# A change to a kernel

A Trainium2 kernel in raw Bass. Each change is traced through the code before it is run; then its result is given, and at the end why.

## The inputs

From the reference program:

~~~python
D_MODEL = 1024
BATCH = 1
SEQ = 1024
DEPTH = 1
DEC_BATCH = 1
DEC_SEQ = 64
PAST_LEN = 128
CHUNK = 64
SB_HEADS = 8
SB_HEAD_DIM = 128
SB_WIDTH = SB_HEADS * SB_HEAD_DIM
Q_BLOCK = 128
HG_HEADS = 8
HG_KEY_DIM = 128
HG_VAL_DIM = 128
HG_KEY_WIDTH = HG_HEADS * HG_KEY_DIM
HG_VAL_WIDTH = HG_HEADS * HG_VAL_DIM
HG_BLOCK = CHUNK // 4
LB_FLOOR = 1e-30
N_EXPERTS = 64
TOP_K = 8
N_GROUPS = 8
TOPK_GROUPS = 4
D_EXPERT = 256
D_SHARED = 256
ROUTE_SCALE = 2.5
EXPERT_BLOCK = 128
NEG_BIG = -1e9
ALPHA = (2 * DEPTH) ** 0.25
BETA = (8 * DEPTH) ** -0.25
LN_EPS = 1e-5
RMS_EPS = 1e-6
IN_SPLITS = (SB_WIDTH, SB_WIDTH, SB_WIDTH, HG_KEY_WIDTH, HG_KEY_WIDTH, HG_VAL_WIDTH, HG_VAL_WIDTH, D_MODEL, D_MODEL)
IN_WIDTH = sum(IN_SPLITS)
kernel_name = "stickbreak_hgrn2_moe_deepnorm_stream"
F32 = jnp.float32
_drawn_inputs = setup_inputs
def setup_inputs(seed: int = 0) -> dict:
    key = jax.random.key(seed)
    ks = jax.random.split(key, 24)
    def nrm(k, shape, scale):
        return jax.random.normal(k, shape, F32) * scale
    col_scale = jnp.asarray(np.concatenate(
        [np.full((s,), BETA if i in (2, 5) else 1.0, np.float32) for i, s in enumerate(IN_SPLITS)]))
    return {
        "x_prompt": nrm(ks[0], (BATCH, SEQ, D_MODEL), 1.0),
        "x_sample": nrm(ks[1], (DEC_BATCH, DEC_SEQ, D_MODEL), 1.0),
        "cache_sb_k": nrm(ks[2], (DEPTH, DEC_BATCH, PAST_LEN, SB_HEADS, SB_HEAD_DIM), 1.0),
        "cache_sb_v": nrm(ks[3], (DEPTH, DEC_BATCH, PAST_LEN, SB_HEADS, SB_HEAD_DIM), BETA),
        "state_hgrn": nrm(ks[4], (DEPTH, DEC_BATCH, HG_HEADS, HG_KEY_DIM, HG_VAL_DIM), 0.5),
        "ln_in_g": 1.0 + nrm(ks[5], (D_MODEL,), 0.02),
        "ln_in_b": nrm(ks[6], (D_MODEL,), 0.02),
        "w_in": nrm(ks[7], (DEPTH, D_MODEL, IN_WIDTH), D_MODEL ** -0.5) * col_scale,
        "w_out": nrm(ks[8], (DEPTH, SB_WIDTH, D_MODEL), SB_WIDTH ** -0.5 * BETA),
        "hg_norm": 1.0 + nrm(ks[9], (DEPTH, HG_VAL_DIM), 0.02),
        "hg_lb_logits": nrm(ks[10], (DEPTH, HG_KEY_WIDTH), 0.1),
        "ln1_g": 1.0 + nrm(ks[11], (DEPTH, D_MODEL), 0.02),
        "ln1_b": nrm(ks[12], (DEPTH, D_MODEL), 0.02),
        "w_router": nrm(ks[13], (DEPTH, D_MODEL, N_EXPERTS), D_MODEL ** -0.5),
        "router_bias": nrm(ks[14], (DEPTH, N_EXPERTS), 0.01),
        "w_exp_gate": nrm(ks[15], (DEPTH, N_EXPERTS, D_MODEL, D_EXPERT), D_MODEL ** -0.5),
        "w_exp_up": nrm(ks[16], (DEPTH, N_EXPERTS, D_MODEL, D_EXPERT), D_MODEL ** -0.5),
        "w_exp_down": nrm(ks[17], (DEPTH, N_EXPERTS, D_EXPERT, D_MODEL), D_EXPERT ** -0.5 * BETA),
        "w_sh_gate": nrm(ks[18], (DEPTH, D_MODEL, D_SHARED), D_MODEL ** -0.5),
        "w_sh_up": nrm(ks[19], (DEPTH, D_MODEL, D_SHARED), D_MODEL ** -0.5),
        "w_sh_down": nrm(ks[20], (DEPTH, D_SHARED, D_MODEL), D_SHARED ** -0.5 * BETA),
        "ln2_g": 1.0 + nrm(ks[21], (DEPTH, D_MODEL), 0.02),
        "ln2_b": nrm(ks[22], (DEPTH, D_MODEL), 0.02),
    }
def setup_inputs(seed=0):
    import zlib
    import numpy as np
    out = dict(_drawn_inputs(seed))
    spreads = {}
    factors = {'cache_sb_k': 3.578, 'state_hgrn': 8.0, 'hg_norm': 3.02, 'ln2_g': 2.749, 'ln2_b': 2.828}
    for name, (base, spread) in spreads.items():
        noise = np.random.default_rng([zlib.crc32(name.encode()), seed]).standard_normal(out[name].shape)
        drawn = base * np.exp(spread * noise) if base else spread * noise
        out[name] = __import__('jax').numpy.asarray(drawn.astype(out[name].dtype))
    for name, factor in factors.items():
        out[name] = (out[name] * factor).astype(out[name].dtype)
    return out
~~~

## The kernel

This version passes the check below. Parts that the changes do not touch are left out, as marked.

~~~python
from contextlib import ExitStack
import concourse.bass as bass
import numpy as np
from concourse import mybir
F32 = mybir.dt.float32
I32 = mybir.dt.int32
U32 = mybir.dt.uint32
F32R = mybir.dt.float32r
ACT = mybir.ActivationFunctionType
ALU = mybir.AluOpType
AX = mybir.AxisListType
P = 128
D = 1024
KT = D // P
SEQ, DEC, PAST = 1024, 64, 128
T = SEQ + DEC
NT = (T + P - 1) // P
HEADS = 8
NE, NGRP, TOPG, TOPK = 64, 8, 4, 8
EPG = NE // NGRP
FE = 256
ROUTE_SCALE = 2.5
NEG_BIG = -1e9
ALPHA = 2.0 ** 0.25
LN_EPS, RMS_EPS = 1e-5, 1e-6
LB_FLOOR = 1e-30
SCALE = P ** -0.5
LN_SHIFT = 50
LN2 = float(np.log(2.0))
# ... lines 30 to 38 stand in the diff
PLACE_CAP = [next(cap for end, cap in RANK_CAPS if r < end) for r in range(NE)]
LEAST = min(PLACE_CAP)
OVB = max(min(n * -(-(T - LEAST) // P), (T * TOPK - n * (LEAST + 1)) // P + n) for n in range(1, NE + 1)
          if n * (LEAST + 1) <= T * TOPK)
SLOTS = NE * CAP + OVB * P
LEVELS = [1, 2, 4, 8, 16, 32, 64]
NL = len(LEVELS)
CHUNKS = [(0, 368), (368, 368), (736, 352)]
(C_SQ, C_SK, C_SV, C_HQ, C_HF, C_HI, C_HG, C_GS, C_GH) = range(0, 9 * D, D)
def rows(t):
    return P if t < NT - 1 else T - P * (NT - 1)
def absolute(dve, out, x):
    return dve.scalar_tensor_tensor(out=out, in0=x, scalar=-1.0, in1=x, op0=ALU.mult, op1=ALU.max)
class Chain:
    def __init__(self, eng, sem):
        self.eng, self.sem, self.n = eng, sem, 0
    def __call__(self, ins):
        self.n += 1
        ins.then_inc(self.sem, 1)
        self.eng.wait_ge(self.sem, self.n)
class Phase:
    def __init__(self, nc, names, software_dma=()):
        self.nc, self.stack = nc, ExitStack()
        self.sems = [self.stack.enter_context(nc.semaphore(n)) for n in names.split()]
        self.queued = [self.sems[names.split().index(n)] for n in software_dma]
# ... lines 64 to 95 left out
def build(nc, a, o):
    ctx = ExitStack()
    with ctx:
        def sb(name, shape, dt=F32):
            return ctx.enter_context(nc.sbuf_tensor(name, shape, dt))
# ... lines 101 to 109 left out
        before = sb("before", [P, P])
# ... lines 111 to 116 left out
        dest_d = dram("dest_d", [P, NT, TOPK], U32)
        picks_d = dram("picks_d", [P, NT, TOPK], U32)
        pairs_d = dram("pairs_d", [P, NT * TOPK * 2], U32)
        step_d, limit_d = dram("step_d", [P, NE]), dram("limit_d", [P, NE])
        def first_experts(stack, suffix):
            return [stack.enter_context(nc.sbuf_tensor(n + suffix, shape, dt)) for n, shape, dt in (
                ("wg", [P, 2, KT, FE], F32), ("wu", [P, 2, KT, FE], F32), ("wd", [P, 2, 2, D], F32), ("xg", [P, 2, GROUPS, D // 4], F32),
                ("tab", [P, NE, 2], U32), ("tabw", [P, NE, 2], F32), ("tb", [NE, CAP, 2], U32), ("tbf", [NE, CAP], F32),
# ... lines 125 to 140 left out
        with Phase(nc, " ".join((SHARED_SEMAPHORES, BRIDGE_SEMAPHORES, EXPERT_SEMAPHORES))) as (block, sems):
# ... lines 142 to 148 left out
            bufs = [wg, wu, wd, xg] + [c2.enter_context(nc.sbuf_tensor(n, shape, F32)) for n, shape in (
                ("sl", [P, 2 * CAP]), ("yo", [P, 2, 2, D]))]
# ... lines 151 to 154 left out
def constants(nc, ident, ones, before):
    with Phase(nc, "set_up") as (block, (set_up,)):
        @block.gpsimd
        def _(pool):
# ... lines 159 to 162 left out
            pool.affine_select(out=before[:, :], in_=before[:, :], compare_op=ALU.is_ge, fill=0.0, base=-1,
                               pattern=[[1, P]], channel_multiplier=-1).then_inc(set_up, 1)
            pool.affine_select(out=ident[:, :], in_=ident[:, :], compare_op=ALU.not_equal, fill=1.0, base=0,
                               pattern=[[-1, P]], channel_multiplier=1).then_inc(set_up, 1)
# ... lines 167 to 178 left out
COLUMNS = {"q": C_SQ, "k": C_SK, "v": C_SV, "hq": C_HQ, "hf": C_HF, "hi": C_HI, "hg": C_HG, "gs": C_GS, "gh": C_GH}
PARTS = [(0, 256), (256, 256), (512, 256), (768, 256), (SEQ, DEC)]
# ... lines 181 to 183 left out
def attention_units():
# ... lines 185 to 189 left out
    out.append((3, NT - 1, SEQ, DEC, 0, True, True, False))
    out.append((3, -1, SEQ, DEC, 0, False, False, True))
    return out
class MixerSteps:
    def __init__(self):
        self.list, self.groups, self.last, self.at = [], [], [], {}
# ... lines 196 to 198 left out
        for h in range(HEADS):
# ... lines 200 to 205 left out
            todo = self.three("hg", h) + self.three("gh", h) + self.three("gs", h)
# ... lines 207 to 225 left out
    def next_head(self, h):
        return sum((self.three(k, h) for k in ("hq", "v", "q", "k", "V", "K")), []) + [("X", h, 0)]
# ... lines 228 to 245 left out
def mixer(nc, a, o, xn_d, st, xT, woh, wol, ps, ident, ones, before, trir, cap, masks, lbc, small, mT_d):
    S = MixerSteps()
# ... lines 248 to 251 left out
    base = 4
# ... lines 253 to 256 left out
    with ExitStack() as c:
        def sb(name, shape, dt=F32):
            return c.enter_context(nc.sbuf_tensor(name, shape, dt))
        w = c.enter_context(Weights(nc, "w_mix"))
        qT, kT, rT, bT, kh, tmp, lsa, hg, gh, gs, oT, osbT = (
            sb(n + "_m", [P, T]) for n in "qT kT rT bT kh tmp lsa hg gh gs oT osbT".split())
# ... lines 263 to 279 left out
        with Phase(nc, "arrived0 arrived1 rounded split mm_done act_read dve_read hn_in ck_in cv_in s_in v_out k_out s_out m_out "
# ... lines 281 to 304 left out
            def destination(kind, h, i):
# ... lines 306 to 308 left out
                if kind == "X":
# ... lines 310 to 313 left out
                return {"q": qT, "k": kT, "v": rT, "hf": bT, "hi": rT, "hg": hg, "gh": gh, "gs": gs, "N": rs}[kind][:, c0:c0 + cw]
            def source(n):
# ... lines 316 to 319 left out
                if kind == "X":
                    return ps[:, bank, 0:P]
                return ps[:, bank, 0:CHUNKS[i][1]]
            def room_for(eng, kind, h, seen):
# ... lines 324 to 332 left out
                if kind == "gs":
                    eng.wait_ge(m_out, 16 * h)
            @block.sync
            def _(sp):
# ... lines 337 to 355 left out
                def cache_keys_in(h):
                    if h:
                        sp.wait_ge(mm_done, S.at["X", h - 1, 0] + 1)
# ... lines 359 to 363 left out
                def merged_out(h):
                    sp.wait_ge(merged, h + 1 if h < HEADS - 1 else HEADS - 1 + len(CHUNKS))
                    sp.dma_start(mT_d[:, h, :], gs[:, :]).then_inc(m_out, 16)
# ... lines 367 to 395 left out
                for g in range(2, NG):
                    load(g)
                    h, i = (g - base) // 9, (g - base) % 9
                    if g >= base and i == 3:
# ... lines 400 to 408 left out
                    if g >= base and i == (5 if h + 1 < HEADS else 4) and h:
                        merged_out(h - 1)
                    if g >= base and i == 6 and h + 1 < HEADS:
# ... lines 412 to 427 left out
            def _(pe):
                def fill(span):
                    for n in range(*span):
# ... lines 431 to 450 left out
                        elif kind == "X":
# ... lines 452 to 461 left out
                def attention(h):
                    u0 = NU * h
                    def scores(n):
# ... lines 465 to 474 left out
                        if j < 0:
                            S.wait_evacuated(pe, read, "X", h, 1)
# ... lines 477 to 523 left out
                    for n in range(NU + 1):
                        if n + LEAD < NU:
                            scores(n + LEAD)
                        fill(S.attn[h][n])
# ... lines 528 to 533 left out
                def hgrn(h):
                    def products(cn):
                        j, c0, m, slot, xo = NT * h + cn, cn * P, rows(cn), cn // 2 % 2, cn % 2 * P
# ... lines 537 to 545 left out
                        for i in SLOT_LEVELS[cn // 2]:
                            xs = x[:, slot, i, xo:xo + m]
# ... lines 548 to 553 left out
                        pe.transpose(ps[:m, KE, 0:P], x[:, slot, NL, xo:xo + m], ident[:, :]).then_inc(ke_done, 1)
# ... lines 555 to 577 left out
                    fill(S.hgrn[h][0])
                    products(0)
                    for cn in range(NT):
                        if cn + 1 < NT:
                            products(cn + 1)
                        fill(S.hgrn[h][cn + 1])
# ... lines 584 to 593 left out
                for t in range(NT):
                    turn(t)
                    if t in (3, 4, 6, 7):
                        n = (3, 4, 6, 7).index(t)
                        fill((n, n + 1))
                fill((4, S.pre[1]))
# ... lines 600 to 602 left out
                fill(S.tail)
            @block.scalar
            def _(act):
                seen = set()
                rounded_next = base
# ... lines 608 to 697 left out
                def hgrn(h):
# ... lines 699 to 717 left out
                    act.activation(eb[:, 0:NT - 1], bT[:, P - 1:SEQ:P], ACT.Exp).then_inc(eb_done, 1)
# ... lines 719 to 725 left out
                    for cn in range(NT):
# ... lines 727 to 731 left out
                        if cn == 5:
# ... lines 733 to 735 left out
                            for kind in ("hg", "gh", "gs"):
# ... lines 737 to 739 left out
                            sigmoid(gs[:, :], gs[:, :])
                            log_set()
                        if cn in (3, 7, 8):
                            b, width = cn // 4 * 512 if cn < 8 else SEQ, DEC if cn == 8 else 512
# ... lines 744 to 791 left out
            def _(dve):
# ... lines 793 to 810 left out
                def last_gates():
                    dve.wait_ge(silu_done, 2 * HEADS)
                    dve.wait_ge(sg_done, 4 * HEADS)
                    dve.tensor_tensor(gs[:, :], gs[:, :], osbT[:, :], ALU.mult).then_inc(g_done, 1)
                    dve.tensor_tensor(gh[:, :], gh[:, :], hg[:, :], ALU.mult).then_inc(g_done, 1)
                def last_merge():
# ... lines 817 to 823 left out
                    for i, (c0, cw) in enumerate(CHUNKS):
# ... lines 825 to 829 left out
                        dve.tensor_tensor(gs[:, part], gs[:, part], gh[:, part], ALU.add).then_inc(merged, 1)
# ... lines 831 to 911 left out
                def hgrn(h):
                    def seg(ap, w_, hw, side):
                        return ap[:, 0:w_].rearrange("p (g u) -> p g u", u=2 * hw)[:, :, side * hw:side * hw + hw]
                    def diffs(p):
# ... lines 916 to 924 left out
                        for i in SLOT_LEVELS[p]:
                            hw = LEVELS[i]
                            mid = b.rearrange("p (g u) -> p g u", u=2 * hw)[:, :, hw - 1:hw].to_broadcast([P, cw // (2 * hw), hw])
# ... lines 928 to 932 left out
                        dve.tensor_tensor(x[:, e0, NL, 0:cw].rearrange("p (g u) -> p g u", u=u),
                                          bs[:, :, u - 1:u].to_broadcast([P, cw // u, u]), bs, ALU.subtract).then_inc(diff_done, 1)
                    def scores(cn):
# ... lines 936 to 945 left out
                        dve.tensor_reduce(aT[:m, j % 2, 0:m], pm[:m, j % 2, 0:s, 0:m].rearrange("p l t -> p t l"), AX.X,
# ... lines 947 to 1054 left out
            def _(pool):
                g = 0
                def split_due(done):
                    nonlocal g
                    while g < NG and (g < 2 or S.last[g - 2] <= done):
# ... lines 1060 to 1062 left out
                        if g < base:
                            pool.tensor_copy(w.high[:, g % 2, :, :], w.raw[:, g % 2, :, :]).then_inc(rounded, 1)
                            pool.wait_ge(rounded, g + 1)
                        else:
                            pool.wait_ge(high_ready, g - base + 1)
                        split_low(pool, w.low[:, g % 2, :, :], w.raw[:, g % 2, :, :], w.high[:, g % 2, :, :]).then_inc(split, 1)
                        g += 1
                def merge(h, i):
# ... lines 1071 to 1082 left out
                    if i == 2:
                        pool.wait_ge(u_raw, 3 * h + 3)
                        pool.tensor_tensor(gs[:, :], gs[:, :], gh[:, :], ALU.add).then_inc(merged, 1)
# ... lines 1086 to 1102 left out
                def hgrn(h):
# ... lines 1104 to 1124 left out
                    for cn in range(NT):
# ... lines 1126 to 1135 left out
                        if cn == 7:
# ... lines 1137 to 1142 left out
                            pool.tensor_tensor(gs[:, :], gs[:, :], osbT[:, :], ALU.mult).then_inc(g_done, 1)
# ... lines 1144 to 1150 left out
                def keep(ap, at, pattern, cm):
                    nonlocal n
                    pool.affine_select(out=ap, in_=ap, compare_op=ALU.is_ge, fill=0.0, base=at, pattern=pattern,
                                       channel_multiplier=cm).then_inc(built, 1)
# ... lines 1155 to 1180 left out
                    hgrn(h)
SHARED_SEMAPHORES = "kept yo0 yo1 xi0 xi1 stored0 stored1 y_left y_right x_clear tab_s early_in"
BRIDGE_SEMAPHORES = ("r_in par_in m_in0 m_in1 x_in0 x_in1 m_high m_low mm_done sum_done dve_s var_ready root_ready scaled y_ready t_done h_copied "
                     "r_done s_done chosen_done routed pos_done slot_read dest_done sent filled w_in g_done u_done sl_done h_done d_done pooled "
                     "cnt_done ranked ordered planned tb_in tb_f tbT_done")
EXPERT_SEMAPHORES = ("x_g_in0 x_g_in1 x_g_in2 x_u_in0 x_u_in1 x_u_in2 x_d_in0 x_d_in1 x_dh x_dl x_xt_done x_g_done x_u_done x_s_done x_h_s "
                     "x_h_high x_h_done x_d_done x_y_ready x_w_ready x_st0 x_st1 x_h2_clear x_y_merged x_ahead_in")
def bridge(nc, block, both, sems, a, ps, ident, ones, before, st, woh, wol, mT_d, xn_d, h2_d, ys_d, tok_d, plan_d, gates_d, only_d, dest_d,
           picks_d, pairs_d, step_d, limit_d, place, order, early):
    ewg, ewu, ewd, exg, tab, tabw, tb, tbf, twice, tabq = early
    FILL = SLOTS // P
    with ExitStack() as c:
        def sb(name, shape, dt=F32):
            return c.enter_context(nc.sbuf_tensor(name, shape, dt))
        mT = sb("mTo", [P, 2, HEADS, P])
        mh, ml = (sb(n, [P, 2, HEADS, P], F32R) for n in ("mTh", "mTl"))
        gcol, bcol = sb("gcol1", [P, D]), sb("bcol1", [P, D])
        y = sb("y1", [P, 2, D])
        xT = sb("h2T", [P, KT, T])
        wr, rb = sb("wr", [P, KT, NE]), sb("rb", [P, NE])
        wg, wu, wd = sb("swg", [P, KT, FE]), sb("swu", [P, KT, FE]), sb("swd", [P, 2, D])
        hT, sl, ys = sb("shT", [P, 2, T]), sb("ssl", [P, 2, 368]), sb("ys", [P, 2, D])
        gates, chosen = sb("gates", [P, NT, NE]), sb("chosen", [P, NT, NE])
        picks = sb("picks", [P, NT, TOPK], U32)
# ... lines 1205 to 1213 stand in the diff
        pairs = sb("pairs", [P, NT, TOPK, 2], U32)
        dest = sb("dest", [P, NT, TOPK], U32)
        num = sb("num", [P, 4, NE])
        quad, quarter = xT[:NE, 0, 0:GROUPS * P].rearrange("e (g q s) -> e g q s", g=GROUPS, q=4), sb("quarter", [P, 1])
        numi, rowi, rowf = sb("numi", [P, NE], I32), sb("rowi", [P, 1], I32), sb("rowf", [P, 1])
# ... lines 1219 to 1225 stand in the diff
        tie, key, more, fewer, room, limit = (hot[:, k, :] for k in range(6))
        OB, TB, RB, POS, G, U = (0, 1), 2, 4, 5, 6, 7
        NUM, BASE, STEP, _ = (num[:, k, :] for k in range(4))
        gu = [(f, ci) for ci in range(3) for f in range(2)]
        down = [(t, b) for t in range(NT) for b in range(2)]
        kept, yo0, yo1, xi0, _, stored0, stored1, y_left, y_right, x_clear, tab_s, early_in = both
        (r_in, par_in, m_in0, m_in1, x_in0, x_in1, m_high, m_low, mm_done, sum_done, dve_s, var_ready, root_ready,
         scaled, y_ready, t_done, h_copied, r_done, s_done, chosen_done, routed, pos_done, slot_read, dest_done, sent,
         filled, w_in, g_done, u_done, sl_done, h_done, d_done, pooled, cnt_done, ranked, ordered, planned,
         tb_in, tb_f, tbT_done) = sems
        x_in, m_in, stored, y_out = (x_in0, x_in1), (m_in0, m_in1), (stored0, stored1), (yo0, yo1)
        def cols(b):
            return slice(b * 512, (b + 1) * 512)
        @block.sync
        def _(sp):
            def m_load(t):
                m = rows(t)
                if t >= 2:
                    sp.wait_ge(m_low, t - 1)
                sp.dma_start(mT[:, t % 2, :, 0:m], mT_d[:, :, t * P:t * P + m]).then_inc(m_in[t % 2], 16)
            def x_load(t):
                m = rows(t)
                if t >= 2:
                    sp.wait_ge(stored[t % 2], 16 * (t // 2))
# ... lines 1250 to 1252 left out
            x_load(0)
            m_load(1)
            x_load(1)
            sp.dma_start(gcol[:, :], a["ln1_g"][0].partition_broadcast(P)).then_inc(par_in, 16)
            sp.dma_start(bcol[:, :], a["ln1_b"][0].partition_broadcast(P)).then_inc(par_in, 16)
            sp.dma_start(wr[:, :, :], a["w_router"][0].rearrange("(k p) n -> p k n", p=P)).then_inc(r_in, 16)
            sp.dma_start(rb[:, :], a["router_bias"][0].partition_broadcast(P)).then_inc(r_in, 16)
            sp.wait_ge(pooled, 4)
            sp.dma_start(tok_d.rearrange("(p n) o -> p (n o)", p=P), fill[:, :]).then_inc(filled, 16)
            for dst, n in ((wg, "w_sh_gate"), (wu, "w_sh_up"), (wd, "w_sh_down")):
                sp.dma_start(dst[:, :, :], a[n][0].rearrange("(k p) n -> p k n", p=P)).then_inc(w_in, 16)
            for t in range(NT):
                m = rows(t)
                if t + 2 < NT:
                    m_load(t + 2)
                sp.wait_ge(y_ready, t + 1)
                sp.dma_start(h2_d[t * P:t * P + m, :], y[:m, t % 2, :]).then_inc(stored[t % 2], 16)
                if t + 2 < NT:
                    x_load(t + 2)
            sp.wait_ge(mm_done, 2 * NT)
            for e in range(STATIC):
                for raw, n in ((ewg, "w_exp_gate"), (ewu, "w_exp_up")):
                    sp.dma_start(raw[:, e, :, :], a[n][0, e]).then_inc(early_in, 16)
                sp.dma_start(ewd[:, e, :, :], a["w_exp_down"][0, e].rearrange("(k p) n -> p k n", p=P)).then_inc(early_in, 16)
# ... lines 1277 to 1284 stand in the diff
            sp.dma_start(tb[:, :, :].rearrange("e s o -> e (s o)"), tok_d[0:NE * CAP, :].rearrange("(e s) o -> e (s o)", e=NE)) \
                .then_inc(tb_in, 16)
            sp.wait_ge(planned, 1)
            sp.dma_start(plan_d[0:OVB, :], plan[0:OVB, 0:1]).then_inc(kept, 16)
            sp.dma_start(plan_d[OVB:OVB + 1, :], plan[0:1, 1:2]).then_inc(kept, 16)
            sp.dma_start(only_d[:, :], only[0:OVB, :]).then_inc(kept, 16)
            sp.dma_start(step_d[:, :], STEP).then_inc(kept, 16)
            sp.dma_start(limit_d[:, :], limit[:, :]).then_inc(kept, 16)
            sp.wait_ge(early_in, 16 * 3 * STATIC)
            sp.wait_ge(stored[0], 16 * 5)
            sp.wait_ge(stored[1], 16 * 4)
        @block.tensor
        def _(pe):
            def project(t, b):
                m = rows(t)
                if b == 0:
                    pe.wait_ge(m_low, t + 1)
                if t:
                    pe.wait_ge(sum_done, 2 * (t - 1) + b + 1)
                for k in range(HEADS):
                    mm = split_product(pe, ps[:m, OB[b], :], mh[:, t % 2, k, 0:m], ml[:, t % 2, k, 0:m], woh[:, k, cols(b)],
                                       wol[:, k, cols(b)], k == 0, k == HEADS - 1)
                mm.then_inc(mm_done, 1)
            def turn(t):
                m = rows(t)
# ... lines 1310 to 1325 left out
            def positions(t):
# ... lines 1327 to 1330 left out
                mm = pe.matmul(ps[:m, POS, 0:NE], before[:m, :m], chosen[:m, t, :], start=True, stop=t == 0)
# ... lines 1332 to 1334 left out
            def counts():
# ... lines 1336 to 1338 left out
                pe.matmul(ps[:, RB, 0:NE], ones[:DEC, :], chosen[:DEC, t, :], start=False, stop=True)
                pe.matmul(ps[:NE, RB, NE:NE + 1], acc[:, t % 2, :], ones[:, 0:1], start=True, stop=False)
                pe.matmul(ps[:NE, RB, NE:NE + 1], chosen[:DEC, t, :], ones[:DEC, 0:1], start=False, stop=True).then_inc(cnt_done, 1)
# ... lines 1342 to 1421 left out
        def _(dve):
            ch = Chain(dve, dve_s)
            def sums(t):
                m = rows(t)
                stt = st[:m, t % 2, :]
                dve.wait_ge(x_in[t % 2], 16 * (t // 2 + 1))
                for b in range(2):
                    half = y[:m, t % 2, cols(b)]
                    dve.wait_ge(mm_done, 2 * t + b + 1)
                    dve.scalar_tensor_tensor(out=half, in0=half, scalar=ALPHA, in1=ps[:m, OB[b], :], op0=ALU.mult,
                                             op1=ALU.add).then_inc(sum_done, 1)
                    dve.wait_ge(sum_done, 2 * t + b + 1)
                    ch(dve.bn_stats(stt[:, 6 * b:6 * b + 6], half))
                ch(dve.bn_aggr(stt[:, 12:14], stt[:, 0:12]))
                dve.tensor_scalar(stt[:, 14:15], stt[:, 13:14], LN_EPS, None, ALU.add).then_inc(var_ready, 1)
            def scale(t):
                m = rows(t)
                yt, stt = y[:m, t % 2, :], st[:m, t % 2, :]
                dve.wait_ge(root_ready, t + 1)
                ch(dve.reciprocal(stt[:, 16:17], stt[:, 15:16]))
                ch(dve.tensor_scalar(yt, yt, stt[:, 12:13], stt[:, 16:17], ALU.subtract, ALU.mult))
                if t == 0:
                    dve.wait_ge(par_in, 32)
                dve.tensor_tensor(yt, yt, gcol[:m, :], ALU.mult).then_inc(scaled, 1)
# ... lines 1446 to 1473 stand in the diff
                    dve.wait_ge(pos_done, t)
                if t == 0:
                    dve.tensor_copy(acc[:, 1, :], chosen[:, 0, :]).then_inc(chosen_done, 1)
                elif t < NT - 1:
                    dve.wait_ge(chosen_done, t)
                    dve.tensor_tensor(acc[:, (t + 1) % 2, :], acc[:, t % 2, :], chosen[:, t, :], ALU.add).then_inc(chosen_done, 1)
                ch(dve.tensor_tensor(gates[:m, t, :], chosen[:m, t, :], sc, ALU.mult))
                ch(dve.tensor_reduce(tot[:m, 0:1], gates[:m, t, :], AX.X, ALU.add))
                ch(dve.reciprocal(tot[:m, 1:2], tot[:m, 0:1]))
                mm = dve.tensor_scalar(gates[:m, t, :], gates[:m, t, :], tot[:m, 1:2], ROUTE_SCALE, ALU.mult, ALU.mult)
                mm.then_inc(routed, 1)
                dve.wait_ge(routed, t + 1)
            def slots(t):
                m = rows(t)
                dve.wait_ge(pos_done, t + 1)
                pos = ps[:m, POS, 0:NE]
                B = [m, TOPK, NE]
# ... lines 1491 to 1503 stand in the diff
                dve.wait_ge(dest_done, t + 1)
            def hidden(n):
                f, ci = gu[n]
                c0, cw = CHUNKS[ci]
                dve.wait_ge(sl_done, n + 1)
                dve.wait_ge(u_done, n + 1)
                dve.tensor_tensor(hT[:, f, c0:c0 + cw], sl[:, n % 2, 0:cw], ps[:, U, 0:cw], ALU.mult).then_inc(h_done, 1)
            def ranks():
                for out, number in ((tie, NUM), (tie_col, rowf[:, 0:1])):
                    ch(dve.tensor_scalar(out[:, :], number, -1.0, float(STATIC), ALU.mult, ALU.add))
                    ch(dve.tensor_scalar(out[:, :], out[:, :], 0.0, float(NE * 2 * SEQ), ALU.max, ALU.mult))
                    ch(dve.tensor_tensor(out[:, :], out[:, :], number, ALU.subtract))
                dve.wait_ge(cnt_done, 1)
                ch(dve.scalar_tensor_tensor(out=key[:, :], in0=ps[:, RB, 0:NE], scalar=float(NE), in1=tie[:, :], op0=ALU.mult,
                                            op1=ALU.add))
                ch(dve.scalar_tensor_tensor(out=key_col[:NE, :], in0=ps[:NE, RB, NE:NE + 1], scalar=float(NE), in1=tie_col[:NE, :],
                                            op0=ALU.mult, op1=ALU.add))
                ch(dve.tensor_scalar(more[:NE, :], key[:NE, :], key_col[:NE, 0:1], None, ALU.is_gt))
                ch(dve.tensor_reduce(place_col[:NE, :], more[:NE, :], AX.X, ALU.add))
                ch(dve.tensor_scalar(fewer[:NE, :], key[:NE, :], key_col[:NE, 0:1], None, ALU.is_lt))
                dve.tensor_scalar(place[:NE, :], NUM[:NE, :], place_col[:NE, 0:1], None, ALU.is_equal).then_inc(ranked, 1)
            def blocks():
                dve.wait_ge(ordered, 1)
                ch(dve.tensor_copy(order[0:1, :], ps[0:1, RB, 2 * NE:3 * NE]))
                ends = [end for end, _ in RANK_CAPS]
                sizes = [cap for _, cap in RANK_CAPS]
                for n in range(len(sizes) - 1):
                    ch(dve.tensor_scalar(cnt[:, 0, :], ps[:, RB, 3 * NE:4 * NE], float(ends[n]), float(sizes[n + 1] - sizes[n]), ALU.is_ge,
                                         ALU.mult))
                    if n == 0:
                        ch(dve.tensor_scalar(room[:, :], cnt[:, 0, :], float(sizes[0]), None, ALU.add))
                    else:
                        ch(dve.tensor_tensor(room[:, :], room[:, :], cnt[:, 0, :], ALU.add))
                ch(dve.tensor_tensor(cnt[:, 0, :], ps[:, RB, 0:NE], room[:, :], ALU.subtract))
                for k in range(-(-(T - LEAST) // P)):
                    ch(dve.tensor_scalar(cnt[:, 1, :], cnt[:, 0, :], float(P * k), None, ALU.is_gt))
                    if k == 0:
                        ch(dve.tensor_copy(cnt[:, 2, :], cnt[:, 1, :]))
                    else:
                        ch(dve.tensor_tensor(cnt[:, 2, :], cnt[:, 2, :], cnt[:, 1, :], ALU.add))
                ch(dve.tensor_tensor_scan(cnt[:, 3, :], one64[:, :], cnt[:, 2, :], 0.0, ALU.mult, ALU.add))
                ch(dve.tensor_tensor(cnt[:, 1, :], cnt[:, 3, :], cnt[:, 2, :], ALU.subtract))
                ch(dve.tensor_tensor(limit[:, :], BASE, room[:, :], ALU.add))
                ch(dve.tensor_scalar(STEP, cnt[:, 1, :], float(P), float(NE * CAP), ALU.mult, ALU.add))
                ch(dve.tensor_tensor(STEP, STEP, limit[:, :], ALU.subtract))
                ch(dve.tensor_scalar(cnt[:, 0, :], cnt[:, 3, :], rowf[:, 0:1], None, ALU.is_le))
                ch(dve.tensor_reduce(planf[:, 0:1], cnt[:, 0, :], AX.X, ALU.add))
                ch(dve.tensor_scalar(planf[:, 0:1], planf[:, 0:1], float(NE - 1), None, ALU.min))
                ch(dve.tensor_copy(planf[:, 1:2], cnt[:, 3, NE - 1:NE]))
                ch(dve.tensor_copy(plan[:, :], planf[:, :]))
                dve.tensor_scalar(only[:, :], NUM, planf[:, 0:1], None, ALU.is_equal).then_inc(planned, 1)
            def tables():
                dve.wait_ge(tb_in, 16)
                dve.tensor_copy(quad[:, :, :, :], tb[:, :, 0].rearrange("e (g s) -> e g s", g=GROUPS).unsqueeze(2)
# ... lines 1558 to 1564 stand in the diff
                dve.wait_ge(tbT_done, 2)
                for j, m in ((0, P), (1, CAP - P)):
                    dve.tensor_copy(tab[:m, :, j], ps[:m, RB, 2 * j * NE:(2 * j + 1) * NE]).then_inc(tab_s, 1)
                    dve.tensor_copy(tabw[:, :, j], ps[:, RB, (2 * j + 1) * NE:(2 * j + 2) * NE]).then_inc(tab_s, 1)
            dve.wait_ge(m_high, 1)
            split_low(dve, ml[:, 0, :, :], mT[:, 0, :, :], mh[:, 0, :, :]).then_inc(m_low, 1)
            dve.wait_ge(pooled, 4)
# ... lines 1572 to 1577 stand in the diff
                scale(t)
                if t == 5:
                    hidden(0)
                if t == 8:
                    hidden(2)
                if t >= 2:
                    route(t - 2)
                if t == 6:
                    hidden(1)
                if t == 8:
                    hidden(3)
                if t >= 3:
                    slots(t - 3)
            route(NT - 2)
            slots(NT - 3)
            route(NT - 1)
            slots(NT - 2)
            hidden(4)
            slots(NT - 1)
            ranks()
            hidden(5)
            blocks()
            tables()
        @block.scalar
        def _(act):
# ... lines 1603 to 1677 left out
        def _(pool):
            def low(t):
                m = rows(t)
                tile = [x[:, t % 2, :, 0:m] for x in (mT, mh, ml)]
                pool.wait_ge(m_high, t + 1)
                split_low(pool, tile[2], tile[0], tile[1]).then_inc(m_low, 1)
            def shift(t):
                m = rows(t)
                pool.wait_ge(scaled, t + 1)
                pool.tensor_tensor(y[:m, t % 2, :], y[:m, t % 2, :], bcol[:m, :], ALU.add).then_inc(y_ready, 1)
            def send(t):
                m = rows(t)
                pool.wait_ge(dest_done, t + 1)
                if t == 0:
                    pool.wait_ge(filled, 16)
                for k in range(TOPK):
                    pool.indirect_dma_start(out=tok_d[:, :], out_offset=bass.IndirectOffsetOnAxis(ap=dest[:m, t, k:k + 1], axis=0),
                                            in_=pairs[:m, t, k, :], in_offset=None, bounds_check=last_slot,
                                            oob_is_err=False).then_inc(sent, 16)
            last_slot = pool.to_reg(SLOTS - 1)
            pool.memset(fill[:, :], NOBODY).then_inc(pooled, 1)
            pool.iota(tokens[:, :], pattern=[[P, NT]], base=0, channel_multiplier=1).then_inc(pooled, 1)
            pool.iota(numi[:, :], pattern=[[1, NE]], base=0, channel_multiplier=0).then_inc(pooled, 1)
            pool.iota(rowi[:, :], pattern=[[0, 1]], base=0, channel_multiplier=1).then_inc(pooled, 1)
            pool.wait_ge(m_low, 1)
# ... lines 1703 to 1716 stand in the diff
                    low(t + 1)
                shift(t)
                if t >= 4:
                    send(t - 4)
            for t in range(NT - 4, NT):
                send(t)
            pool.wait_ge(stored[0], 16 * 5)
            pool.wait_ge(stored[1], 16 * 4)
            last_quarter = pool.to_reg(4 * T - 1)
            pool.wait_ge(mm_done, 2 * NT)
            pool.memset(exg[:, :, :, :], 0.0).then_inc(x_clear, 1)
            pool.wait_ge(x_clear, 1)
            pool.wait_ge(tab_s, 1)
            for g in range(-(-PLACE_CAP[0] // QUAD)):
                pool.indirect_dma_start(out=exg[:, 0, g, :], out_offset=None, in_=h2_d[:, :].rearrange("t (q n) -> (t q) n", q=4),
                                        in_offset=bass.IndirectOffsetOnAxis(ap=tabq[:, g, 0:1], axis=0),
                                        bounds_check=last_quarter, oob_is_err=False).then_inc(xi0, 16)
def experts(nc, block, both, sems, a, ps, ident, h2_d, ys_d, order, tab, tabw, tabq, bufs):
    wg, wu, wd, xg, sl, yo = bufs
    second = [cap - P for cap in PLACE_CAP]
    tiles = [1 + (n > 0) for n in second]
    groups = [-(-cap // QUAD) for cap in PLACE_CAP]
    upto = [sum(tiles[:e]) for e in range(NE + 1)]
    of_buffer = [[sum(tiles[r] for r in range(b, e, 2)) for e in range(NE + 1)] for b in range(2)]
# ... lines 1741 to 1743 left out
    with ExitStack() as c:
        def sb(name, shape, dt=F32):
            return c.enter_context(nc.sbuf_tensor(name, shape, dt))
# ... lines 1747 to 1749 left out
        xT = sb("xgT", [P, 2, KT, CAP])
        hT = sb("hT", [P, 2 * CAP])
# ... lines 1752 to 1985 left out
def late_slots(nc, tok_d, dest_d, picks_d, pairs_d, step_d, limit_d):
    with ExitStack() as c:
        def sb(name, shape, dt=F32):
            return c.enter_context(nc.sbuf_tensor(name, shape, dt))
        dest, picks = sb("ldest", [P, NT, TOPK], U32), sb("lpicks", [P, NT, TOPK], U32)
        pairs, step = sb("lpairs", [P, NT, TOPK, 2], U32), sb("lstep", [P, NE])
        numi, num, limit = sb("lnumi", [P, NE], I32), sb("lnum", [P, NE]), sb("llimit", [P, NE])
        lim = sb("llim", [P, NT * TOPK])
        pf, df, before = (sb(n, [P, NT * TOPK]) for n in ("lpf", "ldf", "lbefore"))
        hot, prod = sb("lhot", [P, TOPK, NE]), sb("lprod", [P, TOPK, NE])
        with Phase(nc, "lin numbered ldve placed lout", ("lout",)) as (block, (lin, numbered, ldve, placed, lout)):
            @block.sync
            def _(sp):
                for dst, src in ((dest[:, :, :], dest_d[:, :, :]), (picks[:, :, :], picks_d[:, :, :]), (step[:, :], step_d[:, :]),
# ... lines 2000 to 2003 left out
            def _(dve):
# ... lines 2005 to 2008 left out
                ch(dve.tensor_copy(pf[:, :], picks[:, :, :].rearrange("p t k -> p (t k)")))
                for t in range(NT):
                    mine = slice(t * TOPK, (t + 1) * TOPK)
                    B = [P, TOPK, NE]
                    ch(dve.tensor_tensor(hot[:, :, :], num[:, :].unsqueeze(1).to_broadcast(B),
                                         pf[:, mine].unsqueeze(2).to_broadcast(B), ALU.is_equal))
                    ch(dve.tensor_tensor(prod[:, :, :], hot[:, :, :], step[:, :].unsqueeze(1).to_broadcast(B), ALU.mult))
                    ch(dve.tensor_reduce(df[:, mine], prod[:, :, :], AX.X, ALU.add))
                    ch(dve.tensor_tensor(prod[:, :, :], hot[:, :, :], limit[:, :].unsqueeze(1).to_broadcast(B), ALU.mult))
                    ch(dve.tensor_reduce(lim[:, mine], prod[:, :, :], AX.X, ALU.add))
                ch(dve.tensor_copy(before[:, :], dest[:, :, :].rearrange("p t k -> p (t k)")))
                ch(dve.tensor_scalar(pf[:, :], before[:, :], float(LATE), -float(LATE), ALU.is_ge, ALU.mult))
                ch(dve.tensor_tensor(before[:, :], before[:, :], pf[:, :], ALU.add))
                ch(dve.tensor_tensor(pf[:, :], before[:, :], lim[:, :], ALU.is_lt))
                ch(dve.tensor_scalar(pf[:, :], pf[:, :], 16.0 * LATE, None, ALU.mult))
                ch(dve.tensor_tensor(df[:, :], df[:, :], before[:, :], ALU.add))
                ch(dve.tensor_tensor(df[:, :], df[:, :], pf[:, :], ALU.add))
                dve.tensor_copy(dest[:, :, :].rearrange("p t k -> p (t k)"), df[:, :]).then_inc(placed, 1)
# ... lines 2027 to 2033 left out
            def _(pool):
                last_slot = pool.to_reg(SLOTS - 1)
                pool.iota(numi[:, :], pattern=[[1, NE]], base=0, channel_multiplier=0).then_inc(numbered, 1)
                pool.wait_ge(placed, 1)
                for t in range(NT):
                    m = rows(t)
                    for k in range(TOPK):
                        pool.indirect_dma_start(out=tok_d[:, :], out_offset=bass.IndirectOffsetOnAxis(ap=dest[:m, t, k:k + 1], axis=0),
                                                in_=pairs[:m, t, k, :], in_offset=None, bounds_check=last_slot,
                                                oob_is_err=False).then_inc(lout, 16)
                pool.wait_ge(lout, 16 * NT * TOPK)
def overflow(nc, a, ps, ident, h2_d, ys_d, tok_d, plan_d, gates_d, only_d, dest_d, picks_d, pairs_d, step_d, limit_d, bufs):
    wg, wu, wd, xg, sl, yo = bufs
    with ExitStack() as c:
        idx = c.enter_context(nc.sbuf_tensor("oidx", [P, 2], U32))
        gr, on, pr = (c.enter_context(nc.sbuf_tensor(n, [P, NE], F32)) for n in ("ogr", "oon", "opr"))
# ... lines 2050 to 2055 left out
        with nc.Fori(0, OVB) as i:
            with nc.If(i < total):
                with Phase(nc, "oin ocl ox ot ocp ogu os oh od osc oy oout oblocks", ("ox", "oout")) as (block, (
                        oin, cleared, ox, ot, ocp, ogu, os_, oh, od, osc, oy, oout, oblocks)):
                    first = NE * CAP + i * P
# ... lines 2061 to 2112 left out
                    def _(dve):
# ... lines 2114 to 2123 left out
                        dve.tensor_reduce(wt_[:, :], pr[:, :], AX.X, ALU.add).then_inc(osc, 1)
# ... lines 2125 to 2193 left out
_OUTS = [(1, SEQ, D), (1, DEC, D), (1, 1, SEQ, HEADS, P), (1, 1, SEQ, HEADS, P), (1, 1, HEADS, P, P),
# ... lines 2195 to 2211 left out
~~~

## The check

Each version is built for the chip and then run in the instruction-level simulator with its race detector on. The run must end, and the outputs must be finite and agree with the reference within bounds. A version can fail by a data race, a semaphore race, a deadlock, NaN or inf, wrong values, a read of memory that it has not written, or a refusal by the build. The simulator fills memory that was never written with NaN and refuses most reads of bytes that still belong to an earlier tile.

## Change 1, to the kernel above

~~~diff
--- before.py
+++ after.py
@@ -30,9 +30,10 @@
 CAP = 192
 LOW = 64
 LATE = 1 << 16
+KEYS = 2 * SEQ
 NOBODY = 4 * T
 STATIC = 2
-RANK_CAPS = [(4, 192), (10, 176), (28, 160), (40, 152), (50, 144), (NE, 128)]
+RANK_CAPS = [(4, 192), (20, 144), (NE, 128)]
 QUAD = 32
 GROUPS = CAP // QUAD
 DEEP = 3
@@ -1205,9 +1206,9 @@
         s = sb("rs_", [P, 2, NE])
         sbm, rep = sb("sbm", [P, NE]), sb("rep", [P, NE])
         g8, gs = sb("g8", [P, NGRP, 8]), sb("gs", [P, NGRP])
-        cmp_ = sb("cmp_", [P, 2, NGRP, NGRP])
-        earlier = sb("earlier", [P, NGRP, NGRP])
-        rank, top, tot = sb("rank", [P, 3, NGRP]), sb("top", [P, 8]), sb("tot", [P, 2])
+        best, left, barred = sb("best", [P, 8]), sb("left", [P, NGRP]), sb("barred", [P, NGRP])
+        top, last_key, tot = sb("top", [P, 8]), sb("last_key", [P, 8]), sb("tot", [P, 2])
+        code, key_base = sb("code", [P, NE]), sb("key_base", [P, NE])
         only = sb("only", [P, NE])
         fill = sb("fill", [P, 2 * FILL], U32)
         tokens = sb("tokens", [P, NT], U32)
@@ -1219,7 +1220,7 @@
         cnt, slot = sb("cnt", [P, 4, NE]), sb("slot", [P, NE])
         acc = sb("acc", [P, 2, NE])
         hot, prod = sb("hot", [P, TOPK, NE]), sb("prod_", [P, TOPK, NE])
-        pf, df = sb("pf", [P, TOPK]), sb("df", [P, TOPK])
+        pf = sb("pf", [P, TOPK])
         one64 = sb("one64", [P, NE])
         plan, planf = sb("plan", [P, 2], I32), sb("planf", [P, 2])
         tie_col, key_col, place_col = (sb(n, [P, 1]) for n in ("tie_col", "key_col", "place_col"))
@@ -1277,8 +1278,8 @@
             sp.wait_ge(routed, NT)
             sp.dma_start(gates_d[0:SEQ, :].rearrange("(t p) e -> p t e", p=P), gates[:, 0:NT - 1, :]).then_inc(kept, 16)
             sp.dma_start(gates_d[SEQ:T, :], gates[:DEC, NT - 1, :]).then_inc(kept, 16)
+            sp.wait_ge(dest_done, NT)
             sp.dma_start(picks_d[:, :, :], picks[:, :, :]).then_inc(kept, 16)
-            sp.wait_ge(dest_done, NT)
             sp.dma_start(dest_d[:, :, :], dest[:, :, :]).then_inc(kept, 16)
             sp.dma_start(pairs_d[:, :], pairs[:, :, :, :].rearrange("p t k o -> p (t k o)")).then_inc(kept, 16)
             sp.wait_ge(sent, 16 * NT * TOPK)
@@ -1446,28 +1447,22 @@
             def route(t):
                 m = rows(t)
                 sc = s[:m, t % 2, :]
-                B = [m, NGRP, NGRP]
                 if t == 0:
-                    dve.wait_ge(pooled, 9)
+                    dve.wait_ge(pooled, 7)
                     dve.wait_ge(r_in, 32)
                 dve.wait_ge(s_done, t + 1)
                 ch(dve.tensor_tensor(sbm[:m, :], sc, rb[:m, :], ALU.add))
                 for g in range(NGRP):
                     ch(dve.max(g8[:m, g, :], sbm[:m, g * EPG:(g + 1) * EPG]))
                 ch(dve.tensor_tensor(gs[:m, :], g8[:m, :, 0], g8[:m, :, 1], ALU.add))
-                own, other = gs[:m, :].unsqueeze(2).to_broadcast(B), gs[:m, :].unsqueeze(1).to_broadcast(B)
-                ch(dve.tensor_tensor(cmp_[:m, 0, :, :], other, own, ALU.is_gt))
-                ch(dve.tensor_tensor(cmp_[:m, 1, :, :], other, own, ALU.is_equal))
-                ch(dve.tensor_tensor(cmp_[:m, 1, :, :], cmp_[:m, 1, :, :], earlier[:m, :, :], ALU.mult))
-                ch(dve.tensor_tensor(cmp_[:m, 0, :, :], cmp_[:m, 0, :, :], cmp_[:m, 1, :, :], ALU.add))
-                ch(dve.tensor_reduce(rank[:m, 0, :], cmp_[:m, 0, :, :], AX.X, ALU.add))
-                ch(dve.tensor_scalar(rank[:m, 1, :], rank[:m, 0, :], float(TOPG), None, ALU.is_lt))
-                ch(dve.tensor_scalar(rank[:m, 2, :], rank[:m, 1, :], -1.0, -NEG_BIG, ALU.add, ALU.mult))
+                ch(dve.max(last_key[:m, :], gs[:m, :]))
+                ch(dve.tensor_copy(best[:m, 0:TOPG], last_key[:m, 0:TOPG]))
+                ch(dve.match_replace(left[:m, :], best[:m, :], gs[:m, :], 4 * NEG_BIG))
+                ch(dve.tensor_scalar(barred[:m, :], left[:m, :], 2 * NEG_BIG, -2 * NEG_BIG, ALU.is_lt, ALU.mult))
                 v3 = sbm[:m, :].rearrange("p (g e) -> p g e", g=NGRP)
-                ch(dve.tensor_tensor(v3, v3, rank[:m, 1, :].unsqueeze(2).to_broadcast([m, NGRP, EPG]), ALU.mult))
-                ch(dve.tensor_tensor(v3, v3, rank[:m, 2, :].unsqueeze(2).to_broadcast([m, NGRP, EPG]), ALU.add))
+                ch(dve.scalar_tensor_tensor(out=v3, in0=barred[:m, :].unsqueeze(2).to_broadcast([m, NGRP, EPG]), scalar=NEG_BIG, in1=v3,
+                                            op0=ALU.add, op1=ALU.min))
                 ch(dve.max(top[:m, :], sbm[:m, :]))
-                ch(dve.max_index(picks[:m, t, :], top[:m, :], sbm[:m, :]))
                 ch(dve.match_replace(rep[:m, :], top[:m, :], sbm[:m, :], 4 * NEG_BIG))
                 ch(dve.tensor_scalar(chosen[:m, t, :], rep[:m, :], 2 * NEG_BIG, None, ALU.is_lt))
                 if t >= 1:
@@ -1491,13 +1486,14 @@
                 ch(dve.tensor_scalar(slot[:m, :], pos, float(CAP), float(LATE), ALU.is_ge, ALU.mult))
                 dve.tensor_tensor(slot[:m, :], slot[:m, :], pos, ALU.add).then_inc(slot_read, 1)
                 dve.wait_ge(slot_read, t + 1)
-                ch(dve.tensor_tensor(slot[:m, :], slot[:m, :], BASE[:m, :], ALU.add))
-                ch(dve.tensor_copy(pf[:m, :], picks[:m, t, :]))
-                ch(dve.tensor_tensor(hot[:m, :, :], NUM[:m, :].unsqueeze(1).to_broadcast(B),
+                ch(dve.tensor_tensor(slot[:m, :], slot[:m, :], key_base[:m, :], ALU.add))
+                ch(dve.tensor_tensor(slot[:m, :], slot[:m, :], chosen[:m, t, :], ALU.mult))
+                ch(dve.max(last_key[:m, :], slot[:m, :]))
+                ch(dve.max_index(picks[:m, t, :], last_key[:m, :], slot[:m, :]))
+                ch(dve.tensor_scalar(pf[:m, :], picks[:m, t, :], float(CAP - KEYS), -1.0, ALU.mult, ALU.add))
+                ch(dve.tensor_tensor(dest[:m, t, :], pf[:m, :], last_key[:m, :], ALU.add))
+                ch(dve.tensor_tensor(hot[:m, :, :], code[:m, :].unsqueeze(1).to_broadcast(B),
                                      pf[:m, :].unsqueeze(2).to_broadcast(B), ALU.is_equal))
-                ch(dve.tensor_tensor(prod[:m, :, :], hot[:m, :, :], slot[:m, :].unsqueeze(1).to_broadcast(B), ALU.mult))
-                ch(dve.tensor_reduce(df[:m, :], prod[:m, :, :], AX.X, ALU.add))
-                ch(dve.tensor_copy(dest[:m, t, :], df[:m, :]))
                 ch(dve.tensor_copy(pairs[:m, t, :, 0], tokens[:m, t:t + 1].to_broadcast([m, TOPK])))
                 ch(dve.tensor_tensor(prod[:m, :, :], hot[:m, :, :], gates[:m, t, :].unsqueeze(1).to_broadcast(B), ALU.mult))
                 dve.tensor_reduce(pairs[:m, t, :, 1].bitcast(F32), prod[:m, :, :], AX.X, ALU.add).then_inc(dest_done, 1)
@@ -1558,7 +1554,7 @@
                                 .to_broadcast([NE, GROUPS, 4, QUAD])).then_inc(tb_f, 1)
                 dve.tensor_copy(tbf[:, :], tb[:, :, 0]).then_inc(tb_f, 1)
                 dve.tensor_copy(twice[:, :, :], tb[:, P:P + LOW, 1].bitcast(F32).unsqueeze(1).to_broadcast([NE, 2, LOW])).then_inc(tb_f, 1)
-                dve.wait_ge(pooled, 13)
+                dve.wait_ge(pooled, 11)
                 dve.wait_ge(tbT_done, 1)
                 dve.tensor_scalar(tabq[:, :, :].rearrange("p g e -> p (g e)"), ps[:, POS, 0:GROUPS * NE], 4.0, quarter[:, 0:1], ALU.mult,
                                   ALU.add).then_inc(tab_s, 1)
@@ -1572,6 +1568,9 @@
             ch(dve.tensor_copy(NUM, numi[:, :]))
             ch(dve.tensor_copy(rowf[:, 0:1], rowi[:, :]))
             ch(dve.tensor_scalar(BASE, NUM, float(CAP), None, ALU.mult))
+            ch(dve.tensor_scalar(key_base[:, :], NUM, float(KEYS), 1.0, ALU.mult, ALU.add))
+            ch(dve.tensor_scalar(code[:, :], NUM, float(CAP - KEYS), -1.0, ALU.mult, ALU.add))
+            ch(dve.memset(best[:, :], -4 * NEG_BIG))
             ch(dve.memset(one64[:, :], 1.0))
             for t in range(NT):
                 sums(t)
@@ -1703,14 +1702,10 @@
             low(1)
             for x in (picks[:, NT - 1, :], dest[:, NT - 1, :], pairs[:, NT - 1, :, :]):
                 pool.memset(x, 0).then_inc(pooled, 1)
-            pool.memset(earlier[:, :, :], 1.0).then_inc(pooled, 1)
-            pool.wait_ge(pooled, 8)
-            pool.affine_select(out=earlier[:, :, :], in_=earlier[:, :, :], compare_op=ALU.is_ge, fill=0.0, base=-1,
-                               pattern=[[1, NGRP], [-1, NGRP]], channel_multiplier=0).then_inc(pooled, 1)
-            pool.wait_ge(pooled, 9)
+            pool.wait_ge(pooled, 7)
             for q in range(4):
                 pool.memset(quarter[QUAD * q:QUAD * (q + 1), :], float(q)).then_inc(pooled, 1)
-            pool.wait_ge(pooled, 13)
+            pool.wait_ge(pooled, 11)
             pool.wait_ge(par_in, 32)
             for t in range(NT):
                 if t >= 1 and t + 1 < NT:
~~~

### Trace

1. The diff, hunk by hunk.
   - Constants: `KEYS = 2048` is added. `RANK_CAPS` goes from six bands to (4,192), (20,144), (64,128).
   - Bridge buffers: `cmp_`, `earlier`, `rank` go. `best`, `left`, `barred`, `last_key` [P,8] and `code`, `key_base` [P,64] come. `df` goes.
   - Sync queue: the `picks_d` store moves behind `wait_ge(dest_done, NT)`.
   - `route`: group choice by `max`/`match_replace`; no `max_index`; `pooled` wait 9 becomes 7.
   - `slots`: keys in `slot`, `picks` written here, `dest` and `hot` formed from the keys.
   - `tables`: `pooled` wait 13 becomes 11.
   - DVE set-up: `key_base`, `code`, `best` are written.
   - Pool: the memset and affine_select of `earlier` go; waits become 7 and 11.

2. Caps. `LEAST` was min = 128 and is still 128, so `OVB` and `SLOTS` do not change. `PLACE_CAP` is 192 for places 0-3, 144 for 4-19, 128 for 20-63. In `blocks`, `len(sizes) - 1` is 2: n=0 gives (place>=4)*(-48)+192, n=1 adds (place>=20)*(-16). Results are 192, 144, 128, as wanted.

3. Do the smaller caps lose tokens? They sum to 768+2304+5632 = 8704 = T*TOPK, so some experts very likely overflow. The `OVB` formula bounds blocks for any load whose overflowing experts hold at least `LEAST + 1` pairs and at most T; no cap is below LEAST. T-128 = 960 needs 8 blocks, and the loop `for k in range(-(-(T - LEAST) // P))` makes 8 trips. At n = 64 the second term is (8704-8256)//128+64 = 67, so tens of blocks are allotted. The count holds.

4. Where do pairs between limit and CAP go? A pair at pos 150 of a 144 expert is first sent to BASE+150. `late_slots` compares with `limit = BASE + room`, finds it not below, and adds STEP. Pairs below the limit get 16*LATE = 1048576, past `last_slot`, and are dropped. This is independent of the number of bands. In `experts`, `second` takes values 64, 16, 0 and `groups` 6, 5, 4, all of which occurred under the old list (192, 144, 128). Its body is left out. The early gather uses `PLACE_CAP[0]` = 192, 6 groups, unchanged.

5. Group choice. `max(last_key, gs)` sorts the eight group scores. `best` holds 4e9 in all columns from the set-up memset, then columns 0-3 are the top four. Could columns 4-7 match something? A group score of 4e9 does not occur, so four entries of `left` become -4e9. `barred` = (left < -2e9)*2e9: 2e9 for a chosen group, 0 otherwise. Then (barred - 1e9) min v3 leaves v3 for chosen groups (1e9 is larger) and gives -1e9 for the rest. Despite its name, `barred` marks the admitted groups, and the arithmetic is right. `TOPG` groups hold 32 real scores, so top 8 never reaches -1e9. Equal group scores: `match_replace` consumes one element per value, so exactly four are taken, which the old `earlier` mask also secured.

6. Operands there: `in0` is a step-0 broadcast [m,8,8] in SBUF; `in1` and output are the same v3 at the same positions, both from partition 0. With two SBUF inputs, the Trainium skill's vector page allows only the 1x or 2x_1P modes for tensor_tensor-like work, so no second-port split reorders halves. `match_replace` has the same argument order as the kept call on `top`. Every new op is wrapped in `ch`, which waits for its own increment, so same-engine reads after writes are fenced.

7. Keys. slot = pos + 65536*(pos>=192), plus `key_base` = 2048e+1, times `chosen`. Unchosen give 0 and chosen at least 1, so the eight largest are exactly the eight chosen. Can two keys collide, since 65536 = 32*2048? Expert e late and expert e+32 not late share the multiple of 2048, but a late pos is >=192 and the other is <192, and pos <= 1087 < 2048. The residues differ, hence keys are distinct. The largest value is 129024+1+65536+1087 = 195648, under 2^24, exact in fp32.

8. `max_index` returns e for each key. pf = e*(192-2048) - 1 = -1856e-1. Adding the key 2048e+1+pos+late gives 192e+pos+late, the old BASE value. Trial: e=63, pos=10: pf=-116929, key=129035, sum 12106 = 63*192+10. `code` uses the same formula on `NUM`, so `hot` is true in exactly one column. `dest` is U32 from fp32 inputs; values are nonnegative integers, so conversion rounds nothing. The U32 input of the pf op converts exactly; the scalars are immediates.

9. The order of the eight picks changes from score order to key order. `picks`, `dest` and both halves of `pairs` come from the same k, and `late_slots` combines them by k. No mismatch arises.

10. Shared `last_key`: the DVE order is route(t-2) then slots(t-3), each use inside `ch` writes before reading. No other engine's printed code touches it. The exchange of contents between route and slots is harmless.

11. Does the DMA of `picks` see late writes? Last trip: slots(8) writes `picks[:64,8]`, waits through `ch`, and its final reduce increments `dest_done` to 9. Sync now waits for 9 first. Leaving the store behind only `routed` would have raced; the move closes it. `kept` still receives the same number of increments.

12. `pooled`: fill and three iotas give 4, then three memsets give 7. Pool waits 7 before four `quarter` memsets give 11. DVE's wait for 7 is met only by the first seven, covering `picks[:,8]` and `dest[:,8]`. The waits 4, 7, 11 are all reachable; sync's wait 4 stands. PE and scalar lines are partly left out, so another waiter on the counter cannot be checked.

13. Initialization: `key_base` and `code` follow NUM after `wait_ge(pooled, 4)` for all partitions; `best` likewise. `BASE` is still written and is read in `blocks`. `left`, `barred`, `last_key` are written for :m before :m reads. For t=8, m=64: picks rows 64-127 stay 0 from Pool and `late_slots` can read them.

14. Removed names: the printed bridge has no remaining use of `cmp_`, `earlier`, `rank`, `df`, or route's `B`; slots keeps its own `B` for `hot` and `prod`. Space: 512+256+96+32 = 896 bytes go, 4*32+2*256 = 640 come, so it shrinks.

15. PSUM: `pos` is read by the same two instructions before `slot_read`; nothing new reads bank POS. `chosen[:m,t]` is written by route(t) before slots(t) and never rewritten.

16. Weighing. No printed line yields a fault. The riskiest new access is the `max_index` search on coded keys, closed by pos < 2048 with late and early residues disjoint. The heavier overflow path and unseen expert lines under fewer second tiles remain the residual risk. The forecast is a pass.

Verdict before the run: it passes the check (chance of passing: 84 in 100).

### Result

The version passed the check.

## Why change 1 passed

A near version failed with a data race:

~~~text
RaceCondition: Serialization hazard (Pool instruction with Q7 core 2 writing SBUF partitions 32-47 then Pool instruction with Q7 core 0 writing SBUF partitions 32-47): the earlier instruction is Pool instruction #996 and engine Pool is only synchronized with Pool instructions through #988 when the current instruction issues; two Q7 cores both reading, or both writing, the same 16 SBUF partitions at the same time can corrupt data and hang the Pool engine (seen on trn2 hardware). Make the Pool engine wait for the earlier instruction's completion before it issues the current one.
Earlier instruction:
[cut]
~~~

From that version to this one:

~~~diff
--- before.py
+++ after.py
@@ -1279,6 +1279,6 @@
             sp.dma_start(gates_d[0:SEQ, :].rearrange("(t p) e -> p t e", p=P), gates[:, 0:NT - 1, :]).then_inc(kept, 16)
             sp.dma_start(gates_d[SEQ:T, :], gates[:DEC, NT - 1, :]).then_inc(kept, 16)
+            sp.wait_ge(dest_done, NT)
             sp.dma_start(picks_d[:, :, :], picks[:, :, :]).then_inc(kept, 16)
-            sp.wait_ge(dest_done, NT)
             sp.dma_start(dest_d[:, :, :], dest[:, :, :]).then_inc(kept, 16)
             sp.dma_start(pairs_d[:, :], pairs[:, :, :, :].rearrange("p t k o -> p (t k o)")).then_inc(kept, 16)
@@ -1703,4 +1703,5 @@
             for x in (picks[:, NT - 1, :], dest[:, NT - 1, :], pairs[:, NT - 1, :, :]):
                 pool.memset(x, 0).then_inc(pooled, 1)
+            pool.wait_ge(pooled, 7)
             for q in range(4):
                 pool.memset(quarter[QUAD * q:QUAD * (q + 1), :], float(q)).then_inc(pooled, 1)
~~~

The easiest place to break is the Pool set-up, where the `earlier` block carried a wait away with it. Three memsets on `picks`, `dest` and `pairs` start at partition 0, so core 2 writes partitions 32-47. The next loop's q=1 memset, `quarter[QUAD * q:QUAD * (q + 1), :]`, starts at partition 32. Cores are counted from the operand's start partition, so core 0 writes 32-47 there. The buffers differ, but the partitions are shared by two cores.

The near version has no Pool wait between these memsets, and its message names this pair of cores: core 2, then core 0, both writing 32-47. Instruction #996 is likely the `pairs` memset, the last before the loop; the message does not name buffers. Pool was synchronized only through #988.

In this version `pool.wait_ge(pooled, 7)` stands between them: 4 earlier increments plus 3 memsets make 7, so all have completed. The kernel before change 1 was protected by `pool.wait_ge(pooled, 9)`. The four `quarter` memsets cover disjoint partitions and need no wait between themselves.

The deciding rule is the message's: two Q7 cores must not write the same 16 partitions at once. The Trainium skill's GPSIMD page adds that consecutive Pool instructions are no barrier between cores. The near version was not run on a chip.

The trace in hindsight. The forecast was right. Step 12 came closest: it counted 4, then 7, then 11 and noted that Pool waits for 7 before the `quarter` memsets. It treated that wait only as a reachable count and never said that it separates two Q7 cores on partitions 32-47, so the risk that the near version exposed was not weighed.

The recount agrees: caps sum to 8704, the largest key is 195648, the trial gives 12106, and 896 bytes go for 640.

The pass settles in the simulator the doubts left by unprinted lines: the `experts` body under the new caps (steps 4 and 16) and other waiters on `pooled` (step 12). It settles nothing about the chip.

To carry over. When a removed block takes a Pool wait with it, check whether the Pool instructions on either side start at different partitions and so put two Q7 cores on the same 16 partitions, even in different buffers; keep a completion wait between them.
